# A change to a kernel

A Trainium2 kernel in Tile for eight cores. Each change is traced through the code before it is run; then its result is given, and at the end why.

## The inputs

From the reference program:

~~~python
D_MODEL = 2048
BATCH = 1
SEQ = 512
DEPTH = 1
GRID_W = 64
R_HEADS = 16
R_HEAD_DIM = 64
R_WIDTH = R_HEADS * R_HEAD_DIM
DECAY_LORA = 64
ICLR_LORA = 64
A_Q_HEADS = 16
A_KV_HEADS = 4
A_HEAD_DIM = 64
A_GROUP = A_Q_HEADS // A_KV_HEADS
A_WIDTH = A_Q_HEADS * A_HEAD_DIM
A_KV_WIDTH = A_KV_HEADS * A_HEAD_DIM
AXIS_DIM = A_HEAD_DIM // 2
Q_BLOCK = 128
ROPE_THETA = 10000.0
N_BRANCHES = 2
NORM_EPS = 1e-6
GN_EPS = 64e-5
SHIFT_SIZES = (R_WIDTH, R_WIDTH, R_WIDTH, 2 * DECAY_LORA, 2 * ICLR_LORA)
SHIFT_WIDTH = 3 * R_WIDTH + 2 * DECAY_LORA + 2 * ICLR_LORA
REST_SIZES = (R_WIDTH, A_WIDTH, A_KV_WIDTH, A_KV_WIDTH, A_WIDTH, N_BRANCHES * D_MODEL)
D_IN = SHIFT_WIDTH + 2 * R_WIDTH // 2 * 1 + 2 * A_WIDTH + 2 * A_KV_WIDTH + N_BRANCHES * D_MODEL - R_WIDTH + R_WIDTH // 1 * 0
kernel_name = "hybrid_rwkv7_axial_gqa_gated_block"
_first_inputs = setup_float32
_narrow_inputs = setup_float32
~~~

The reference program's inputs, by name, type and shape, before any split over the cores:

~~~text
x: bfloat16 [1, 512, 2048]
norm_g: bfloat16 [1, 2048]
w_in: bfloat16 [1, 2048, 11008]
shift_mu: bfloat16 [1, 2, 3328]
w0: bfloat16 [1, 2, 1024]
w_up: bfloat16 [1, 2, 64, 1024]
a0: bfloat16 [1, 2, 1024]
a_up: bfloat16 [1, 2, 64, 1024]
k_k: bfloat16 [1, 1024]
k_a: bfloat16 [1, 1024]
r_k: bfloat16 [1, 1024]
gn_w: bfloat16 [1, 1024]
gn_b: bfloat16 [1, 1024]
q_norm_g: bfloat16 [1, 64]
k_norm_g: bfloat16 [1, 64]
w_branch_rwkv: bfloat16 [1, 1024, 2048]
w_branch_attn: bfloat16 [1, 1024, 2048]
w_out: bfloat16 [1, 2048, 2048]
final_norm_g: bfloat16 [2048]
~~~

## The kernel

This version passes the check below. Parts that the changes do not touch are left out, as marked.

~~~python
from contextlib import ExitStack
import numpy as np
import ml_dtypes
import concourse.bass as bass
import concourse.tile as tile
from concourse import mybir
from concourse.masks import make_identity
BF = mybir.dt.bfloat16
F32 = mybir.dt.float32
ACT = mybir.ActivationFunctionType
ALU = mybir.AluOpType
AX = mybir.AxisListType
ALL = ("core_a", "core_b", "hbm")
GROUPS = [list(range(8))]
T, D, KT = 512, 2048, 16
NC4 = 12
KDEC = float(np.exp(-0.5))
def input_shard_spec():
    return {
        "w0": (None, None, ALL),
        "w_up": (None, None, None, ALL),
        "a0": (None, None, ALL),
        "a_up": (None, None, None, ALL),
        "k_k": (None, ALL),
        "k_a": (None, ALL),
        "r_k": (None, ALL),
        "gn_w": (None, ALL),
        "gn_b": (None, ALL),
        "w_branch_rwkv": (None, None, ALL),
        "w_branch_attn": (None, None, ALL),
        "w_out": (None, None, ALL),
        "final_norm_g": (ALL,),
    }
def _constants():
    p = np.arange(128)
    ident = np.eye(128)
    blockones = (p[:, None] // 64 == p[None, :] // 64).astype(np.float64)
    center = ident - blockones / 64.0
    perm = np.zeros((128, 128))
    for i in range(64):
        perm[2 * i + 1, 2 * i] = -1.0
        perm[2 * i, 2 * i + 1] = 1.0
    low = (p[:, None] < 64).astype(np.float64)
    dup = low * (p[:, None] == p[None, :] % 64)
    dperm = np.concatenate([perm[:, 0:64], perm[:, 0:64]], axis=1) * low
    ones64 = low * np.ones((128, 128))
    q = p % 64
    f = np.arange(64)
    masks = []
    for d in range(2):
        before = (q[:, None] < f[None, :]) if d == 0 else (q[:, None] > f[None, :])
        upto = before | (q[:, None] == f[None, :])
        after = (q[:, None] > f[None, :]) if d == 0 else (q[:, None] < f[None, :])
        masks += [-1.0 * before, 1.0 * upto, -1.0 * after]
    eye = (q[:, None] == f[None, :]).astype(np.float64)
    cb = np.concatenate([ident, blockones, center, perm, dup, dperm, ones64] + masks + [eye], axis=1)
    t = np.arange(T)
    freqs = 10000.0 ** (-np.arange(0, 32, 2, dtype=np.float64) / 32.0)
    ang = np.concatenate([(t // 64)[:, None] * freqs, (t % 64)[:, None] * freqs], axis=1)
    pair = q // 2
    cs = np.concatenate([np.cos(ang)[:, pair].T, np.sin(ang)[:, pair].T], axis=1)
    return cb.astype(ml_dtypes.bfloat16), cs.astype(np.float32)
def kernel(tc, ins, outs):
    nc = tc.nc
    V, A, G, PE, SP = nc.vector, nc.scalar, nc.gpsimd, nc.tensor, nc.sync
    x, w_in, out = ins["x"], ins["w_in"], outs[0]
    pid = nc.partition_id()
    cb_np, cs_np = _constants()
    cb_d = nc.inline_tensor(cb_np, name="cbt")
    cs_d = nc.inline_tensor(cs_np, name="cst")
    stack = ExitStack()
    with stack:
        sb = stack.enter_context(tc.sbuf_pool(name="sb", bufs=1))
        mmp = stack.enter_context(tc.psum_pool(name="mm", bufs=2))
        axp = stack.enter_context(tc.psum_pool(name="aux", bufs=4))
        atp = stack.enter_context(tc.psum_pool(name="atp", bufs=2))
        def S(shape, name, dt=BF, tag=None, bufs=None):
            if tag is None:
                return sb.tile(shape, dt, name=name)
            return sb.tile(shape, dt, name=name, tag=tag, bufs=bufs)
        def aux(shape, dt=F32):
            return axp.tile(shape, dt, name="aux", tag="aux")
        def mmt():
            return mmp.tile([128, T], F32, name="mm", tag="mm")
        def att(shape, dt=F32):
            return atp.tile(shape, dt, name="att", tag="att")
        xt = [S([128, D], f"x{i}", tag="c4", bufs=NC4) for i in range(4)]
        prow_g = S([16, 128], "prow_g")
        prow = S([21, 128], "prow")
        mu = ins["shift_mu"]
        ident0 = S([128, 128], "ident0")
        make_identity(nc, ident0[:])
        ET = mybir.EngineType
        phase1 = ExitStack()
        phase1.enter_context(tc.manual_schedule(engines={ET.SP, ET.PE, ET.Activation, ET.DVE}))
        A.preload_act_table_set("natural_log_exp_and_others")
        def after(bi, other):
            tc.add_manual_dep(bi.ins, other.ins.name, mybir.DependencyInfo(
                mybir.DependencyClass.Sync, mybir.DependencyReason.DATA), reason="dma order")
        def ldx(i):
            SP.dma_start(out=xt[i][:], in_=x[0, i * 128:(i + 1) * 128, :])
        def ldmu(i):
            m3 = mu[0, i, 0:3072].rearrange("(j r c) -> j r c", j=3, r=8)
            SP.dma_start(out=prow[3 * i:3 * i + 3, :], in_=m3[:, bass.ds(pid, 1), :].rearrange("j r c -> j (r c)"))
            SP.dma_start(out=prow[6 + 2 * i:8 + 2 * i, :], in_=mu[0, i, 3072:3328].rearrange("(j c) -> j c", j=2))
        ldx(0)
        SP.dma_start(out=prow_g[:], in_=ins["norm_g"][0, :].rearrange("(a p) -> a p", p=128))
        ldx(1)
        ldmu(0)
        ldx(2)
        ldmu(1)
        ldx(3)
        SP.dma_start(out=prow[10:12, :], in_=ins["w0"][0])
        SP.dma_start(out=prow[12:14, :], in_=ins["a0"][0])
        for i, nm in enumerate(["k_k", "k_a", "r_k", "gn_w", "gn_b"]):
            SP.dma_start(out=prow[14 + i:15 + i, :], in_=ins[nm][0:1, :])
        for j, nm in enumerate(["q_norm_g", "k_norm_g"]):
            SP.dma_start(out=prow[19 + j:20 + j, :].rearrange("o (e c) -> o e c", e=2),
                         in_=ins[nm][0:1, :].unsqueeze(1).to_broadcast([1, 2, 64]))
        junk = S([128, 1024], "junk", tag="f2", bufs=9)
        junk2 = S([128, 1024], "junk2", tag="f2", bufs=9)
        gate = [None]
        def loadw(name, parts, eng=SP):
            n = sum(c for _, c in parts)
            t = S([128, KT, n], name, tag="c4", bufs=NC4)
            o = 0
            for col, c in parts:
                bi = eng.dma_start(out=t[:, :, o:o + c],
                                   in_=w_in[0, :, bass.ds(col, c)].rearrange("(k p) c -> p k c", p=128))
                if gate[0] is not None:
                    after(bi, gate[0])
                o += c
            return t
        def load2(name, rows, nk=KT):
            ts = []
            for i in range(nk // 8):
                t = S([128, 8, 256], f"{name}{i}", tag="c4", bufs=NC4)
                bi = SP.dma_start(out=t[:], in_=rows[i * 1024:(i + 1) * 1024].rearrange("(k p) c -> p k c", p=128))
                if gate[0] is not None:
                    after(bi, gate[0])
                ts.append(t)
            return ts
        w_lora = load2("w_lora", w_in[0, :, 3072:3328])
        w_k = loadw("w_k", [(pid * 128 + 1024, 128)])
        upw = S([128, 2, 128], "upw")
        SP.dma_start(out=upw[:, 0, :], in_=ins["w_up"][0].rearrange("d r c -> (d r) c"))
        SP.dma_start(out=upw[:, 1, :], in_=ins["a_up"][0].rearrange("d r c -> (d r) c"))
        w_r = loadw("w_r", [(pid * 128, 128)])
        cb = S([128, cb_np.shape[1]], "cb")
        SP.dma_start(out=cb[:], in_=cb_d[:, :])
        ident, blockones, center, perm = (cb[:, i * 128:(i + 1) * 128] for i in range(4))
        dup, dperm, ones64 = (cb[0:64, i * 128:(i + 1) * 128] for i in range(4, 7))
        m0 = 7 * 128
        maskT = [cb[:, m0 + 192 * d: m0 + 192 * d + 128] for d in range(2)]
        maskN = [cb[:, m0 + 192 * d + 128: m0 + 192 * d + 192] for d in range(2)]
        eye = cb[:, m0 + 384: m0 + 448]
        w_v = loadw("w_v", [(pid * 128 + 2048, 128)])
        epsx = S([128, 1], "epsx", F32)
        V.memset(epsx[:], 1e-6)
        epsgn = S([128, 1], "epsgn", F32)
        V.memset(epsgn[:], 64e-5)
        ln220 = S([128, 1], "ln220", F32)
        V.memset(ln220[:], float(10.0 * np.log(2.0)))
        gT = S([128, 16], "gT", F32)
        pg = aux([128, 16], BF)
        PE.transpose(pg[:], prow_g[:], ident0[0:16, 0:16])
        V.tensor_copy(gT[:], pg[:])
        PADC = 2
        hT = S([128, KT, T + 2 * PADC], "hT", tag="hT", bufs=1)
        G.memset(hT[:, :, 0:PADC], 0.0)
        G.memset(hT[:, :, T + PADC:], 0.0)
        ssx = S([128, 4, 2], "ssx", F32)
        rsx = S([128, 4], "rsx", F32)
        dg = S([128, 4, 128], "dg")
        def stats(i):
            A.activation(junk[:], xt[i][:, 0:1024], ACT.Square, accum_out=ssx[:, i, 0:1])
            V.scalar_tensor_tensor(junk2[:], xt[i][:, 1024:2048], 1.0, xt[i][:, 1024:2048], ALU.mult, ALU.mult, accum_out=ssx[:, i, 1:2])
            V.tensor_tensor(rsx[:, i:i + 1], ssx[:, i, 0:1], ssx[:, i, 1:2], ALU.add)
            A.activation(rsx[:, i:i + 1], rsx[:, i:i + 1], ACT.Ln, scale=1.0 / D, bias=epsx[:])
            A.activation(rsx[:, i:i + 1], rsx[:, i:i + 1], ACT.Exp, scale=-0.5)
            V.tensor_scalar(dg[:, i, :], ident0[:], rsx[:, i:i + 1], None, ALU.mult)
        stats(0)
        for i in range(4):
            lo = PADC + i * 128
            pts = []
            for g in range(4):
                if i % 2 == 0:
                    pt = aux([128, 4, 128])
                else:
                    pt = (mmt() if g < 2 else att([128, T]))[:].rearrange("p (k t) -> p k t", k=4)
                pts.append(pt)
                for k4 in range(4):
                    k = g * 4 + k4
                    PE.matmul(pt[:, k4, :], xt[i][:, k * 128:(k + 1) * 128], dg[:, i, :], start=True, stop=True)
            if i < 3:
                stats(i + 1)
            for g in range(4):
                nv = (4, 4, 2, 0)[g]
                if nv:
                    V.tensor_tensor(hT[:, g * 4:g * 4 + nv, lo:lo + 128], pts[g][:, 0:nv, :],
                                    gT[:, g * 4:g * 4 + nv].unsqueeze(2).to_broadcast([128, nv, 128]), ALU.mult)
                for k4 in range(nv, 4):
                    k = g * 4 + k4
                    A.activation(hT[:, k, lo:lo + 128], pts[g][:, k4, :], ACT.Copy, scale=gT[:, k:k + 1])
        def proj(ps, w, lo, n, c0_=0, cn=128):
            for k in range(KT):
                PE.matmul(ps, w[:, k, c0_:c0_ + cn] if not isinstance(w, list) else w[k // 8][:, k % 8, c0_:c0_ + cn], hT[:, k, PADC + lo:PADC + lo + n], start=(k == 0), stop=(k == KT - 1))
        par = S([128, 21], "par", F32)
        pp = att([128, 22], BF)
        PE.transpose(pp[:, 0:21], prow[:], ident0[0:21, 0:21])
        V.tensor_copy(par[:], pp[:, 0:21])
        def pc(i):
            return par[:, i:i + 1]
        c0 = S([128, 5], "c0", F32)
        V.tensor_tensor(c0[:, 0:3], par[:, 0:3], par[:, 3:6], ALU.add)
        V.tensor_tensor(c0[:, 3:5], par[:, 6:8], par[:, 8:10], ALU.add)
        V.tensor_scalar(c0[:], c0[:], -1.0, 1.0, ALU.mult, ALU.add)
        half = S([128, 6], "half", F32)
        V.tensor_scalar(half[:, 0:4], par[:, 10:14], 0.5, None, ALU.mult)
        V.tensor_scalar(half[:, 4:5], pc(15), 0.5, None, ALU.mult)
        V.tensor_scalar(half[:, 5:6], pc(15), -0.5, 1.0, ALU.mult, ALU.add)
        qg8 = S([128, 1], "qg8", F32)
        V.tensor_scalar(qg8[:], pc(19), 0.125, None, ALU.mult)
        ps_l = aux([128, 2, 66])
        for j in range(2):
            for k in range(KT):
                PE.matmul(ps_l[:, j, :], w_lora[k // 8][:, k % 8, 128 * j:128 * j + 128], hT[:, k, bass.ds(pid * 64 + (PADC - 1), 66)],
                          start=(k == 0), stop=(k == KT - 1))
        lsh = S([128, 2, 64], "lsh", F32)
        lown = S([128, 2, 64], "lown")
        for j in range(2):
            A.activation(lsh[:, j, :], ps_l[:, j, 1:65], ACT.Copy, scale=c0[:, 3 + j:4 + j])
            V.scalar_tensor_tensor(lsh[:, j, :], ps_l[:, j, 0:64], pc(6 + j), lsh[:, j, :], ALU.mult, ALU.add)
            dst = lsh if j == 0 else lown
            V.scalar_tensor_tensor(dst[:, j, :], ps_l[:, j, 2:66], pc(8 + j), lsh[:, j, :], ALU.mult, ALU.add)
        A.activation(lown[:, 0, :], lsh[:, 0, :], ACT.Tanh)
        lall = S([128, 8, 128], "lall")
        oa_all = S([128, 8, T], "oa_all")
        PAT = "R p f -> S p R f"
        with tc.collective(replica_groups=GROUPS, shared_outs=[lall[:], oa_all[:]], sems=2) as cc1:
            cc1.remote_dma_broadcast_einops(lall[:], lown[:].rearrange("p j t -> p (j t)"), remote_sem=cc1.sems[0], repeat=PAT)
            cc1.wait_inc(cc1.sems[0], 16, acquire=[lall[:]])
        smask = [S([128, T], f"smask{d}") for d in range(2)]
        for d in range(2):
            G.memset(smask[d][:], 1.0)
            edge = 0 if d == 0 else 63
            G.memset(smask[d][:].rearrange("p (n t) -> p n t", t=64)[:, :, edge:edge + 1], 0.0)
        sh = [S([128, T], f"sh{j}", F32, tag="f2", bufs=9) for j in range(3)]
        shb = [S([128, T], f"shb{j}") for j in range(3)]
        rb, kb, vb = shb
        v3 = lambda t: t[:].rearrange("p (n t) -> p n t", t=64)
        def shift(j, ps):
            A.activation(sh[j][:], ps[:], ACT.Copy, scale=c0[:, j:j + 1])
            V.scalar_tensor_tensor(sh[j][:, 1:T], ps[:, 0:T - 1], pc(j), sh[j][:, 1:T], ALU.mult, ALU.add)
            V.scalar_tensor_tensor(shb[j][:, 0:T - 1], ps[:, 1:T], pc(3 + j), sh[j][:, 0:T - 1], ALU.mult, ALU.add)
            V.tensor_copy(shb[j][:, T - 1:T], sh[j][:, T - 1:T])
        lws, thas, cums, E1, e2s, ar, bt, kt_, keff = [], [], [], [], [], [], [], [], []
        ps_k = mmt()
        proj(ps_k[:], w_k, 0, T)
        ps_r = mmt()
        proj(ps_r[:, 0:256], w_r, 0, 256)
        pws, pas = [], []
        for d in range(2):
            rows = slice(64 * d, 64 * d + 64)
            pw = aux([128, T])
            gate[0] = PE.matmul(pw[:].rearrange("p (r t) -> p r t", r=8), upw[rows, 0, :], lall[rows, :, 0:64], start=True, stop=True)
            pws.append(pw)
        for d in range(2):
            rows = slice(64 * d, 64 * d + 64)
            pa = aux([128, T])
            PE.matmul(pa[:].rearrange("p (r t) -> p r t", r=8), upw[rows, 1, :], lall[rows, :, 64:128], start=True, stop=True)
            pas.append(pa)
        w_q = loadw("w_q", [(pid * 128 + 4352, 128)])
        kvh = pid // 2
        w_kv = loadw("w_kv", [(kvh * 64 + 5376, 64), (kvh * 64 + 5632, 64)])
        cs = S([128, 2 * T], "cs", F32, tag="PTc", bufs=1)
        after(SP.dma_start(out=cs[:], in_=cs_d[:, :]), gate[0])
        cosT, sinT = cs[:, 0:T], cs[:, T:2 * T]
        shift(1, ps_k)
        for d in range(2):
            lw = S([128, T], f"lw{d}", F32, tag="f2", bufs=9)
            A.activation(lw[:], pws[d][:], ACT.Tanh, scale=0.5, bias=half[:, d:d + 1])
            lws.append(lw)
        ksqr = S([128, T], "ksqr", tag="b1", bufs=8)
        A.activation(ksqr[:], kb[:], ACT.Square, scale=pc(14))
        for d in range(2):
            tha = S([128, T], f"tha{d}", tag="b1", bufs=8)
            A.activation(tha[:], pas[d][:], ACT.Tanh, scale=0.5, bias=half[:, 2 + d:3 + d])
            thas.append(tha)
        inv = [S([128, T], f"inv{i}", F32, tag="f2", bufs=9) for i in range(3)]
        pkk = aux([128, T])
        PE.matmul(pkk[:], blockones, ksqr[:], start=True, stop=True)
        proj(ps_r[:, 256:512], w_r, 256, 256)
        for d in range(2):
            V.tensor_scalar(lws[d][:], lws[d][:], -0.5 * KDEC, -0.5 * KDEC, ALU.mult, ALU.add)
            cum = S([128, T], f"cum{d}", F32, tag="f2", bufs=9)
            if d == 0:
                V.tensor_tensor_scan(cum[:], smask[0][:], lws[d][:], 0.0, ALU.mult, ALU.add)
                V.tensor_scalar(inv[0][:], pkk[:], 1e-24, None, ALU.max)
            else:
                V.tensor_tensor_scan(cum[:, ::-1], smask[1][:, ::-1], lws[d][:, ::-1], 0.0, ALU.mult, ALU.add)
            cums.append(cum)
            e1 = S([128, 8, 65], f"e1{d}")
            G.memset(e1[:, :, 64 * d:64 * d + 1], 1.0)
            E1.append(e1)
            e2s.append(S([128, T], f"e2{d}", tag="b1", bufs=8))
        A.preload_act_table_set("natural_log_exp_and_others")
        A.activation(inv[0][:], inv[0][:], ACT.Ln, scale=float(2.0 ** 20))
        A.activation(inv[0][:], inv[0][:], ACT.Exp, scale=-0.5, bias=ln220[:])
        kkn = S([128, T], "kkn")
        V.scalar_tensor_tensor(kkn[:], kb[:], pc(14), inv[0][:], ALU.mult, ALU.mult)
        for d in range(2):
            o = 1 - d
            A.activation(E1[d][:, :, o:o + 64], v3(cums[d]), ACT.Exp)
            A.activation(e2s[d][:], cums[d][:], ACT.Exp, scale=-1.0)
        ps_v = mmt()
        proj(ps_v[:], w_v, 0, T)
        for d in range(2):
            o = 1 - d
            tha, e1, e2 = thas[d], E1[d], e2s[d]
            inc, exc = e1[:, :, o:o + 64], e1[:, :, 1 - o:65 - o]
            ar_d = S([128, 2, 8, 64], f"ar{d}")
            sg = S([128, T], f"sg{d}", tag="b1", bufs=8)
            V.tensor_scalar(sg[:], tha[:], 0.5, 0.5, ALU.mult, ALU.add)
            bt_d = S([128, T], f"bt{d}")
            V.tensor_tensor(sg[:], sg[:], kkn[:], ALU.mult)
# ... lines 327 to 344 left out
        (wb_r,) = load2("wb_r", ins["w_branch_rwkv"][0], 8)
        w_o = load2("w_o", ins["w_out"][0])
        xo = S([128, 4, 256], "xo")
        after(SP.dma_start(out=xo[:], in_=x[0, :, bass.ds(pid * 256, 256)].rearrange("(i p) c -> p i c", p=128)), gate[0])
        gf = S([128, 256], "gf")
        after(SP.dma_start(out=gf[:], in_=ins["final_norm_g"][:].unsqueeze(0).to_broadcast([128, 256])), gate[0])
# ... lines 351 to 361 left out
        RH = [S([128, 2, 4, 2, 64], f"RH{d}") for d in range(2)]
        btt = [S([128, 4, 128], f"btt{d}") for d in range(2)]
        ktt = [S([128, 4, 128], f"ktt{d}") for d in range(2)]
        def tr4(srcs):
            p_ = aux([128, 4, 128], BF)
            for b in range(4):
                PE.transpose(p_[:, b, :], srcs(b), ident)
            return p_
# ... lines 370 to 377 left out
        AM, KM, NM, XT = [], [], [], []
# ... lines 379 to 461 left out
        for d in range(2):
            WU = WUs[d]
# ... lines 464 to 476 left out
        for d in range(2):
            WU = WUs[d]
# ... lines 479 to 495 left out
        for i in range(1, 7):
            for d in range(2):
                n, nx = orders[d][i], orders[d][i + 1]
                dcol = 64 if d == 0 else 0
                pS = aux([128, 64])
                for h in range(2):
                    PE.matmul(pS[hs(h), :], PTm[d][hs(h), n, :], Sst[d][hs(h), n, :], start=True, stop=True)
                V.scalar_tensor_tensor(Sst[d][:, nx, :], pS[:], E1[d][:, n, dcol:dcol + 1], Qh[d][:, n, :], ALU.mult, ALU.add)
        ps_q = mmt()
        proj(ps_q[:], w_q, 0, T)
        qg = S([128, T], "qg", tag="b1", bufs=8)
        qsq = S([128, T], "qsq", tag="b1", bufs=8)
        A.activation(qsq[:], ps_q[:], ACT.Square)
        A.activation(qg[:], ps_q[:], ACT.Copy, scale=qg8[:])
        ps_kv = mmt()
        proj(ps_kv[:], w_kv, 0, T)
        kg = S([64, T], "kg", tag="b1", bufs=8)
        ksq = S([64, T], "ksq", tag="b1", bufs=8)
        va = S([128, T], "va")
        A.activation(ksq[:], ps_kv[0:64, :], ACT.Square)
        A.activation(kg[:], ps_kv[0:64, :], ACT.Copy, scale=par[0:64, 20:21])
        V.tensor_copy(va[64:128, :], ps_kv[64:128, :])
        for i, (lhs, sq) in ((1, (blockones, qsq)), (2, (ones64, ksq))):
            p_ = att([128, T])
            PE.matmul(p_[:], lhs, sq[:], start=True, stop=True)
            if i == 1:
                A.preload_act_table_set("natural_log_exp_and_others")
# ... lines 523 to 525 left out
        for i, (lhs1, lhs2, src, nm) in enumerate(((None, perm, qg, "q"), (dup, dperm, kg, "k"))):
# ... lines 527 to 547 left out
        PT = S([128, 2, 4, T], "PT", tag="PTc", bufs=1)
        for qt in range(4):
            for e in range(2):
# ... lines 551 to 553 left out
                nm = sb.tile([128, 1], F32, name=f"nm{qt}{e}")
                V.tensor_reduce(nm[:], psc[:], AX.X, ALU.max, negate=True)
                pe_ = S([128, T], f"pe{qt}{e}", tag="pe", bufs=3)
                sm = sb.tile([128, 1], F32, name=f"sm{qt}{e}")
                A.activation(pe_[:], psc[:], ACT.Exp, bias=nm[:], accum_out=sm[:])
                V.reciprocal(sm[:], sm[:])
                V.tensor_scalar(pe_[:], pe_[:], sm[:], None, ALU.mult)
                p_ = att([128, 4, 128], BF)
                for c in range(4):
                    PE.transpose(p_[:, c, :], pe_[:, c * 128:(c + 1) * 128], ident)
                A.copy(PT[:, e, :, qt * 128:(qt + 1) * 128], p_[:])
        zs = S([128, 6, T], "zs")
        for i, (w, c) in enumerate(((w_za, 0), (w_zr, 0), (w_ga, 0), (w_ga, 128), (w_gr, 0), (w_gr, 128))):
            ps = mmt()
            proj(ps[:], w, 0, T, c0_=c)
            if i % 2 == 0:
                A.activation(zs[:, i, :], ps[:], ACT.Copy, scale=0.5)
            else:
                V.tensor_scalar(zs[:, i, :], ps[:], 0.5, None, ALU.mult)
        tz = S([128, 2, T], "tz")
        A.activation(tz[:], zs[:, 0:2, :], ACT.Tanh)
        A.activation(zs[:, 2:6, :], zs[:, 2:6, :], ACT.Tanh)
        for i in range(2):
            V.scalar_tensor_tensor(zs[:, i, :], tz[:, i, :], 1.0, zs[:, i, :], ALU.add, ALU.mult)
        V.tensor_scalar(zs[:, 2:6, :], zs[:, 2:6, :], 0.5, 0.5, ALU.mult, ALU.add)
        sza, szr = zs[:, 0, :], zs[:, 1, :]
        sga, sgr = zs[:, 2:4], zs[:, 4:6]
        po = att([128, T])
        for c in range(4):
            for e in range(2):
                PE.matmul(po[hs(e), :], vat[:, c, :], PT[:, e, c, :], start=(c == 0), stop=(c == 3))
        oa = S([128, T], "oa")
        V.tensor_tensor(oa[:], po[:], sza, ALU.mult)
        cc1.remote_dma_broadcast_einops(oa_all[:], oa[:], remote_sem=cc1.sems[1], repeat=PAT)
        cc1.wait_inc(cc1.sems[1], 16, acquire=[oa_all[:]])
        ma = S([128, 2, T], "ma")
        for m in range(2):
            pm = mmt()
            for k in range(8):
                PE.matmul(pm[:], wb_a[:, k, m * 128:(m + 1) * 128], oa_all[:, k, :], start=(k == 0), stop=(k == 7))
            V.tensor_tensor(ma[:, m, :], pm[:], sga[:, m, :], ALU.mult)
        pO = aux([128, 8, 64])
        for n in range(8):
            for h in range(2):
                ds_ = [d for d in range(2) if not (d == 0 and n == 0) and not (d == 1 and n == 7)]
                for i, d in enumerate(ds_):
                    PE.matmul(pO[hs(h), n, :], Sst[d][hs(h), n, :], Rp[d][hs(h), n, :], start=(i == 0), stop=(i == len(ds_) - 1))
# ... lines 601 to 609 left out
        A.preload_act_table_set("natural_log_exp_and_others")
        A.activation(grs[:], pvr[:], ACT.Ln, scale=1.0 / 64, bias=epsgn[:])
        A.activation(grs[:], grs[:], ACT.Exp, scale=-0.5)
        gnv = S([128, T], "gnv", F32, tag="f2", bufs=9)
        V.tensor_tensor(gnv[:], pcn[:], grs[:], ALU.mult)
        V.scalar_tensor_tensor(gnv[:], gnv[:], pc(17), cvb[:], ALU.mult, ALU.add)
        orr = S([128, T], "orr")
        V.tensor_tensor(orr[:], gnv[:], szr, ALU.mult)
        W2 = 258
        or_all = S([128, 8, T], "or_all", tag="hT", bufs=1)
        mg_all = [S([128, 8, 256], f"mgall{i}", tag="c4", bufs=NC4) for i in range(4)]
        yall = [S([128, 8, W2], f"yall{i}", tag="c4", bufs=NC4) for i in range(4)]
        cc2_cm = tc.collective(replica_groups=GROUPS, shared_outs=[t[:] for t in [or_all] + mg_all + yall], sems=9)
        cc2 = stack.enter_context(cc2_cm)
        def gather2(i, dst, src):
            cc2.remote_dma_broadcast_einops(dst, src, remote_sem=cc2.sems[i], repeat=PAT)
            cc2.wait_inc(cc2.sems[i], 16, acquire=[dst])
        gather2(0, or_all[:], orr[:])
        for i in range(4):
            tok = slice(i * 128, (i + 1) * 128)
            pm = mmt()
            for m in range(2):
                for k in range(8):
                    PE.matmul(pm[:, m * 128:(m + 1) * 128], wb_r[:, k, m * 128:(m + 1) * 128], or_all[:, k, tok], start=(k == 0), stop=(k == 7))
            mr = S([128, 2, 128], f"mr{i}", F32, tag="f2", bufs=9)
            mg = S([128, 2, 128], f"mg{i}")
            V.tensor_tensor(mr[:], pm[:, 0:256].rearrange("p (m t) -> p m t", m=2), sgr[:, :, tok], ALU.mult)
            V.tensor_tensor(mg[:], mr[:], ma[:, :, tok], ALU.add)
            gather2(1 + i, mg_all[i][:], mg[:].rearrange("p m t -> p (m t)"))
        for i in range(4):
            tok = slice(i * 128, (i + 1) * 128)
            py = aux([128, 256])
            for k in range(KT):
                PE.matmul(py[:], mg_all[i][:, k // 2, (k % 2) * 128:(k % 2) * 128 + 128], w_o[k // 8][:, k % 8, :], start=(k == 0), stop=(k == KT - 1))
            y = S([128, 256], f"y{i}", F32, tag="f2", bufs=9)
            ys = S([128, 256], f"ys{i}", F32, tag="f2", bufs=9)
            msg = S([128, W2], f"msg{i}")
            V.tensor_tensor(y[:], py[:], xo[:, i, :], ALU.add)
            sy = S([128, 1], f"sy{i}", F32)
            A.activation(ys[:], y[:], ACT.Square, accum_out=sy[:])
            V.tensor_copy(msg[:, 256:257], sy[:])
            V.tensor_tensor(msg[:, 257:258], sy[:], msg[:, 256:257], ALU.subtract)
            V.tensor_tensor(msg[:, 0:256], y[:], gf[:], ALU.mult)
            gather2(5 + i, yall[i][:], msg[:])
        A.preload_act_table_set("natural_log_exp_and_others")
        for i in range(4):
            tok = slice(i * 128, (i + 1) * 128)
            st = S([128, 1], f"st{i}", F32)
            V.tensor_reduce(st[:], yall[i][:, :, 256:258], AX.XY, ALU.add)
            A.activation(st[:], st[:], ACT.Ln, scale=1.0 / D, bias=epsx[:])
            A.activation(st[:], st[:], ACT.Exp, scale=-0.5)
            fo = S([128, 8, 256], f"fo{i}", tag="c4", bufs=NC4)
            V.tensor_scalar(fo[:], yall[i][:, :, 0:256], st[:], None, ALU.mult)
            SP.dma_start(out=out[0, tok, :].rearrange("p (r c) -> p r c", r=8), in_=fo[:])
~~~

## The check

Each version is built for the chip and then run in the instruction-level simulator with its race detector on. The run must end, and the outputs must be finite and agree with the reference within bounds. A version can fail by a data race, a semaphore race, a deadlock, NaN or inf, wrong values, a read of memory that it has not written, or a refusal by the build. The simulator fills memory that was never written with NaN and refuses most reads of bytes that still belong to an earlier tile. Tile gives a tile its slot at its first write; tiles of one tag take their slots in the order in which the code first writes them, while other ready work may be reordered; a deadlock over slots is found when the kernel is built.

## Change 1, to the kernel above

~~~diff
--- before.py
+++ after.py
@@ -13,7 +13,7 @@
 ALL = ("core_a", "core_b", "hbm")
 GROUPS = [list(range(8))]
 T, D, KT = 512, 2048, 16
-NC4 = 12
+NC4 = 11
 KDEC = float(np.exp(-0.5))
 def input_shard_spec():
     return {
@@ -59,15 +59,18 @@
     ang = np.concatenate([(t // 64)[:, None] * freqs, (t % 64)[:, None] * freqs], axis=1)
     pair = q // 2
     cs = np.concatenate([np.cos(ang)[:, pair].T, np.sin(ang)[:, pair].T], axis=1)
-    return cb.astype(ml_dtypes.bfloat16), cs.astype(np.float32)
+    fl = np.ones((8, 66))
+    fl[0, 64] = fl[7, 65] = 0.0
+    return cb.astype(ml_dtypes.bfloat16), cs.astype(np.float32), fl.astype(np.float32)
 def kernel(tc, ins, outs):
     nc = tc.nc
     V, A, G, PE, SP = nc.vector, nc.scalar, nc.gpsimd, nc.tensor, nc.sync
     x, w_in, out = ins["x"], ins["w_in"], outs[0]
     pid = nc.partition_id()
-    cb_np, cs_np = _constants()
+    cb_np, cs_np, fl_np = _constants()
     cb_d = nc.inline_tensor(cb_np, name="cbt")
     cs_d = nc.inline_tensor(cs_np, name="cst")
+    fl_d = nc.inline_tensor(fl_np, name="flt")
     stack = ExitStack()
     with stack:
         sb = stack.enter_context(tc.sbuf_pool(name="sb", bufs=1))
@@ -84,7 +87,8 @@
             return mmp.tile([128, T], F32, name="mm", tag="mm")
         def att(shape, dt=F32):
             return atp.tile(shape, dt, name="att", tag="att")
-        xt = [S([128, D], f"x{i}", tag="c4", bufs=NC4) for i in range(4)]
+        xw = S([66, D], "xw", tag="c4", bufs=NC4)
+        flag = S([66, 1], "flag", F32)
         prow_g = S([16, 128], "prow_g")
         prow = S([21, 128], "prow")
         mu = ins["shift_mu"]
@@ -93,30 +97,26 @@
         ET = mybir.EngineType
         phase1 = ExitStack()
         phase1.enter_context(tc.manual_schedule(engines={ET.SP, ET.PE, ET.Activation, ET.DVE}))
+        def after(bi, other):
+            tc.add_manual_dep(bi.ins, getattr(other, "ins", other).name, mybir.DependencyInfo(
+                mybir.DependencyClass.Sync, mybir.DependencyReason.DATA), reason="dma order")
+        SP.dma_start(out=xw[0:64, :], in_=x[0, bass.ds(pid * 64, 64), :])
+        SP.dma_start(out=xw[64:65, :], in_=x[0, bass.ds((pid * 64 + (T - 1)) % T, 1), :])
+        SP.dma_start(out=xw[65:66, :], in_=x[0, bass.ds((pid * 64 + 64) % T, 1), :])
+        A.dma_start(out=flag[:], in_=fl_d[bass.ds(pid, 1), :].rearrange("o p -> p o"))
+        A.dma_start(out=prow_g[:], in_=ins["norm_g"][0, :].rearrange("(a p) -> a p", p=128))
+        A.dma_start(out=prow[10:12, :], in_=ins["w0"][0])
+        A.dma_start(out=prow[12:14, :], in_=ins["a0"][0])
         A.preload_act_table_set("natural_log_exp_and_others")
-        def after(bi, other):
-            tc.add_manual_dep(bi.ins, other.ins.name, mybir.DependencyInfo(
-                mybir.DependencyClass.Sync, mybir.DependencyReason.DATA), reason="dma order")
-        def ldx(i):
-            SP.dma_start(out=xt[i][:], in_=x[0, i * 128:(i + 1) * 128, :])
-        def ldmu(i):
+        for i in range(2):
             m3 = mu[0, i, 0:3072].rearrange("(j r c) -> j r c", j=3, r=8)
-            SP.dma_start(out=prow[3 * i:3 * i + 3, :], in_=m3[:, bass.ds(pid, 1), :].rearrange("j r c -> j (r c)"))
-            SP.dma_start(out=prow[6 + 2 * i:8 + 2 * i, :], in_=mu[0, i, 3072:3328].rearrange("(j c) -> j c", j=2))
-        ldx(0)
-        SP.dma_start(out=prow_g[:], in_=ins["norm_g"][0, :].rearrange("(a p) -> a p", p=128))
-        ldx(1)
-        ldmu(0)
-        ldx(2)
-        ldmu(1)
-        ldx(3)
-        SP.dma_start(out=prow[10:12, :], in_=ins["w0"][0])
-        SP.dma_start(out=prow[12:14, :], in_=ins["a0"][0])
+            G.dma_start(out=prow[3 * i:3 * i + 3, :], in_=m3[:, bass.ds(pid, 1), :].rearrange("j r c -> j (r c)"))
+            G.dma_start(out=prow[6 + 2 * i:8 + 2 * i, :], in_=mu[0, i, 3072:3328].rearrange("(j c) -> j c", j=2))
         for i, nm in enumerate(["k_k", "k_a", "r_k", "gn_w", "gn_b"]):
-            SP.dma_start(out=prow[14 + i:15 + i, :], in_=ins[nm][0:1, :])
+            G.dma_start(out=prow[14 + i:15 + i, :], in_=ins[nm][0:1, :])
         for j, nm in enumerate(["q_norm_g", "k_norm_g"]):
-            SP.dma_start(out=prow[19 + j:20 + j, :].rearrange("o (e c) -> o e c", e=2),
-                         in_=ins[nm][0:1, :].unsqueeze(1).to_broadcast([1, 2, 64]))
+            G.dma_start(out=prow[19 + j:20 + j, :].rearrange("o (e c) -> o e c", e=2),
+                        in_=ins[nm][0:1, :].unsqueeze(1).to_broadcast([1, 2, 64]))
         junk = S([128, 1024], "junk", tag="f2", bufs=9)
         junk2 = S([128, 1024], "junk2", tag="f2", bufs=9)
         gate = [None]
@@ -145,16 +145,6 @@
         upw = S([128, 2, 128], "upw")
         SP.dma_start(out=upw[:, 0, :], in_=ins["w_up"][0].rearrange("d r c -> (d r) c"))
         SP.dma_start(out=upw[:, 1, :], in_=ins["a_up"][0].rearrange("d r c -> (d r) c"))
-        w_r = loadw("w_r", [(pid * 128, 128)])
-        cb = S([128, cb_np.shape[1]], "cb")
-        SP.dma_start(out=cb[:], in_=cb_d[:, :])
-        ident, blockones, center, perm = (cb[:, i * 128:(i + 1) * 128] for i in range(4))
-        dup, dperm, ones64 = (cb[0:64, i * 128:(i + 1) * 128] for i in range(4, 7))
-        m0 = 7 * 128
-        maskT = [cb[:, m0 + 192 * d: m0 + 192 * d + 128] for d in range(2)]
-        maskN = [cb[:, m0 + 192 * d + 128: m0 + 192 * d + 192] for d in range(2)]
-        eye = cb[:, m0 + 384: m0 + 448]
-        w_v = loadw("w_v", [(pid * 128 + 2048, 128)])
         epsx = S([128, 1], "epsx", F32)
         V.memset(epsx[:], 1e-6)
         epsgn = S([128, 1], "epsgn", F32)
@@ -165,46 +155,46 @@
         pg = aux([128, 16], BF)
         PE.transpose(pg[:], prow_g[:], ident0[0:16, 0:16])
         V.tensor_copy(gT[:], pg[:])
-        PADC = 2
-        hT = S([128, KT, T + 2 * PADC], "hT", tag="hT", bufs=1)
-        G.memset(hT[:, :, 0:PADC], 0.0)
-        G.memset(hT[:, :, T + PADC:], 0.0)
-        ssx = S([128, 4, 2], "ssx", F32)
-        rsx = S([128, 4], "rsx", F32)
-        dg = S([128, 4, 128], "dg")
-        def stats(i):
-            A.activation(junk[:], xt[i][:, 0:1024], ACT.Square, accum_out=ssx[:, i, 0:1])
-            V.scalar_tensor_tensor(junk2[:], xt[i][:, 1024:2048], 1.0, xt[i][:, 1024:2048], ALU.mult, ALU.mult, accum_out=ssx[:, i, 1:2])
-            V.tensor_tensor(rsx[:, i:i + 1], ssx[:, i, 0:1], ssx[:, i, 1:2], ALU.add)
-            A.activation(rsx[:, i:i + 1], rsx[:, i:i + 1], ACT.Ln, scale=1.0 / D, bias=epsx[:])
-            A.activation(rsx[:, i:i + 1], rsx[:, i:i + 1], ACT.Exp, scale=-0.5)
-            V.tensor_scalar(dg[:, i, :], ident0[:], rsx[:, i:i + 1], None, ALU.mult)
-        stats(0)
-        for i in range(4):
-            lo = PADC + i * 128
-            pts = []
-            for g in range(4):
-                if i % 2 == 0:
-                    pt = aux([128, 4, 128])
-                else:
-                    pt = (mmt() if g < 2 else att([128, T]))[:].rearrange("p (k t) -> p k t", k=4)
-                pts.append(pt)
+        ssx = S([66, 2], "ssx", F32)
+        rsx = S([66, 1], "rsx", F32)
+        dg = S([66, 66], "dg")
+        A.activation(junk[0:66, :], xw[:, 0:1024], ACT.Square, accum_out=ssx[:, 0:1])
+        V.scalar_tensor_tensor(junk2[0:66, :], xw[:, 1024:2048], 1.0, xw[:, 1024:2048], ALU.mult, ALU.mult, accum_out=ssx[:, 1:2])
+        V.tensor_tensor(rsx[:], ssx[:, 0:1], ssx[:, 1:2], ALU.add)
+        A.activation(rsx[:], rsx[:], ACT.Ln, scale=1.0 / D, bias=epsx[0:66, :])
+        A.activation(rsx[:], rsx[:], ACT.Exp, scale=-0.5)
+        V.tensor_scalar(dg[:], ident0[0:66, 0:66], rsx[:], flag[:], ALU.mult, ALU.mult)
+        hown = S([128, KT, 64], "hown")
+        hedge = S([128, KT, 2], "hedge")
+        for g in range(4):
+            pt = aux([128, 4, 66])
+            for k4 in range(4):
+                k = g * 4 + k4
+                PE.matmul(pt[:, k4, :], xw[:, k * 128:(k + 1) * 128], dg[:], start=True, stop=True)
+            gs = slice(g * 4, g * 4 + 4)
+            if g < 3:
+                V.tensor_tensor(hown[:, gs, :], pt[:, :, 0:64], gT[:, gs].unsqueeze(2).to_broadcast([128, 4, 64]), ALU.mult)
+            else:
                 for k4 in range(4):
-                    k = g * 4 + k4
-                    PE.matmul(pt[:, k4, :], xt[i][:, k * 128:(k + 1) * 128], dg[:, i, :], start=True, stop=True)
-            if i < 3:
-                stats(i + 1)
-            for g in range(4):
-                nv = (4, 4, 2, 0)[g]
-                if nv:
-                    V.tensor_tensor(hT[:, g * 4:g * 4 + nv, lo:lo + 128], pts[g][:, 0:nv, :],
-                                    gT[:, g * 4:g * 4 + nv].unsqueeze(2).to_broadcast([128, nv, 128]), ALU.mult)
-                for k4 in range(nv, 4):
-                    k = g * 4 + k4
-                    A.activation(hT[:, k, lo:lo + 128], pts[g][:, k4, :], ACT.Copy, scale=gT[:, k:k + 1])
-        def proj(ps, w, lo, n, c0_=0, cn=128):
+                    A.activation(hown[:, g * 4 + k4, :], pt[:, k4, 0:64], ACT.Copy, scale=gT[:, g * 4 + k4:g * 4 + k4 + 1])
+            V.tensor_tensor(hedge[:, gs, :], pt[:, :, 64:66], gT[:, gs].unsqueeze(2).to_broadcast([128, 4, 2]), ALU.mult)
+        NQ = 4
+        hq = [S([128, 8, KT // NQ, 64], f"hq{i}", tag="hq", bufs=4) for i in range(NQ)]
+        lall = S([128, 8, 128], "lall")
+        oa_all = S([128, 8, T], "oa_all")
+        PAT = "R p f -> S p R f"
+        cc1 = phase1.enter_context(tc.collective(replica_groups=GROUPS, shared_outs=[t[:] for t in hq + [lall, oa_all]], sems=NQ + 2))
+        for q in range(NQ):
+            kq = KT // NQ
+            cc1.remote_dma_broadcast_einops(hq[q][:].rearrange("p r k t -> p r (k t)"),
+                                            hown[:, q * kq:(q + 1) * kq, :].rearrange("p k t -> p (k t)"),
+                                            remote_sem=cc1.sems[q], repeat=PAT)
+            cc1.wait_inc(cc1.sems[q], 16, acquire=[hq[q][:]])
+        def proj(ps, w, r0=0, nr=8, c0_=0, cn=128):
             for k in range(KT):
-                PE.matmul(ps, w[:, k, c0_:c0_ + cn] if not isinstance(w, list) else w[k // 8][:, k % 8, c0_:c0_ + cn], hT[:, k, PADC + lo:PADC + lo + n], start=(k == 0), stop=(k == KT - 1))
+                wk = w[k // 8][:, k % 8, c0_:c0_ + cn] if isinstance(w, list) else w[:, k, c0_:c0_ + cn]
+                PE.matmul(ps.rearrange("p (r t) -> p r t", t=64), wk, hq[k // kq][:, r0:r0 + nr, k % kq, :],
+                          start=(k == 0), stop=(k == KT - 1))
         par = S([128, 21], "par", F32)
         pp = att([128, 22], BF)
         PE.transpose(pp[:, 0:21], prow[:], ident0[0:21, 0:21])
@@ -224,8 +214,11 @@
         ps_l = aux([128, 2, 66])
         for j in range(2):
             for k in range(KT):
-                PE.matmul(ps_l[:, j, :], w_lora[k // 8][:, k % 8, 128 * j:128 * j + 128], hT[:, k, bass.ds(pid * 64 + (PADC - 1), 66)],
-                          start=(k == 0), stop=(k == KT - 1))
+                wk = w_lora[k // 8][:, k % 8, 128 * j:128 * j + 128]
+                PE.matmul(ps_l[:, j, 1:65], wk, hown[:, k, :], start=(k == 0), stop=(k == KT - 1))
+            for k in range(KT):
+                wk = w_lora[k // 8][:, k % 8, 128 * j:128 * j + 128]
+                PE.matmul(ps_l[:, j, 0:66:65], wk, hedge[:, k, :], start=(k == 0), stop=(k == KT - 1))
         lsh = S([128, 2, 64], "lsh", F32)
         lown = S([128, 2, 64], "lown")
         for j in range(2):
@@ -234,12 +227,19 @@
             dst = lsh if j == 0 else lown
             V.scalar_tensor_tensor(dst[:, j, :], ps_l[:, j, 2:66], pc(8 + j), lsh[:, j, :], ALU.mult, ALU.add)
         A.activation(lown[:, 0, :], lsh[:, 0, :], ACT.Tanh)
-        lall = S([128, 8, 128], "lall")
-        oa_all = S([128, 8, T], "oa_all")
-        PAT = "R p f -> S p R f"
-        with tc.collective(replica_groups=GROUPS, shared_outs=[lall[:], oa_all[:]], sems=2) as cc1:
-            cc1.remote_dma_broadcast_einops(lall[:], lown[:].rearrange("p j t -> p (j t)"), remote_sem=cc1.sems[0], repeat=PAT)
-            cc1.wait_inc(cc1.sems[0], 16, acquire=[lall[:]])
+        cc1.remote_dma_broadcast_einops(lall[:], lown[:].rearrange("p j t -> p (j t)"), remote_sem=cc1.sems[NQ], repeat=PAT)
+        cc1.wait_inc(cc1.sems[NQ], 16, acquire=[lall[:]])
+        gate[0] = cc1.last_trigger
+        w_r = loadw("w_r", [(pid * 128, 128)])
+        cb = S([128, cb_np.shape[1]], "cb")
+        SP.dma_start(out=cb[:], in_=cb_d[:, :])
+        ident, blockones, center, perm = (cb[:, i * 128:(i + 1) * 128] for i in range(4))
+        dup, dperm, ones64 = (cb[0:64, i * 128:(i + 1) * 128] for i in range(4, 7))
+        m0 = 7 * 128
+        maskT = [cb[:, m0 + 192 * d: m0 + 192 * d + 128] for d in range(2)]
+        maskN = [cb[:, m0 + 192 * d + 128: m0 + 192 * d + 192] for d in range(2)]
+        eye = cb[:, m0 + 384: m0 + 448]
+        w_v = loadw("w_v", [(pid * 128 + 2048, 128)])
         smask = [S([128, T], f"smask{d}") for d in range(2)]
         for d in range(2):
             G.memset(smask[d][:], 1.0)
@@ -256,14 +256,14 @@
             V.tensor_copy(shb[j][:, T - 1:T], sh[j][:, T - 1:T])
         lws, thas, cums, E1, e2s, ar, bt, kt_, keff = [], [], [], [], [], [], [], [], []
         ps_k = mmt()
-        proj(ps_k[:], w_k, 0, T)
+        proj(ps_k[:], w_k)
         ps_r = mmt()
-        proj(ps_r[:, 0:256], w_r, 0, 256)
+        proj(ps_r[:, 0:256], w_r, 0, 4)
         pws, pas = [], []
         for d in range(2):
             rows = slice(64 * d, 64 * d + 64)
             pw = aux([128, T])
-            gate[0] = PE.matmul(pw[:].rearrange("p (r t) -> p r t", r=8), upw[rows, 0, :], lall[rows, :, 0:64], start=True, stop=True)
+            PE.matmul(pw[:].rearrange("p (r t) -> p r t", r=8), upw[rows, 0, :], lall[rows, :, 0:64], start=True, stop=True)
             pws.append(pw)
         for d in range(2):
             rows = slice(64 * d, 64 * d + 64)
@@ -290,7 +290,7 @@
         inv = [S([128, T], f"inv{i}", F32, tag="f2", bufs=9) for i in range(3)]
         pkk = aux([128, T])
         PE.matmul(pkk[:], blockones, ksqr[:], start=True, stop=True)
-        proj(ps_r[:, 256:512], w_r, 256, 256)
+        proj(ps_r[:, 256:512], w_r, 4, 4)
         for d in range(2):
             V.tensor_scalar(lws[d][:], lws[d][:], -0.5 * KDEC, -0.5 * KDEC, ALU.mult, ALU.add)
             cum = S([128, T], f"cum{d}", F32, tag="f2", bufs=9)
@@ -314,7 +314,7 @@
             A.activation(E1[d][:, :, o:o + 64], v3(cums[d]), ACT.Exp)
             A.activation(e2s[d][:], cums[d][:], ACT.Exp, scale=-1.0)
         ps_v = mmt()
-        proj(ps_v[:], w_v, 0, T)
+        proj(ps_v[:], w_v)
         for d in range(2):
             o = 1 - d
             tha, e1, e2 = thas[d], E1[d], e2s[d]
@@ -502,13 +502,13 @@
                     PE.matmul(pS[hs(h), :], PTm[d][hs(h), n, :], Sst[d][hs(h), n, :], start=True, stop=True)
                 V.scalar_tensor_tensor(Sst[d][:, nx, :], pS[:], E1[d][:, n, dcol:dcol + 1], Qh[d][:, n, :], ALU.mult, ALU.add)
         ps_q = mmt()
-        proj(ps_q[:], w_q, 0, T)
+        proj(ps_q[:], w_q)
         qg = S([128, T], "qg", tag="b1", bufs=8)
         qsq = S([128, T], "qsq", tag="b1", bufs=8)
         A.activation(qsq[:], ps_q[:], ACT.Square)
         A.activation(qg[:], ps_q[:], ACT.Copy, scale=qg8[:])
         ps_kv = mmt()
-        proj(ps_kv[:], w_kv, 0, T)
+        proj(ps_kv[:], w_kv)
         kg = S([64, T], "kg", tag="b1", bufs=8)
         ksq = S([64, T], "ksq", tag="b1", bufs=8)
         va = S([128, T], "va")
@@ -565,7 +565,7 @@
         zs = S([128, 6, T], "zs")
         for i, (w, c) in enumerate(((w_za, 0), (w_zr, 0), (w_ga, 0), (w_ga, 128), (w_gr, 0), (w_gr, 128))):
             ps = mmt()
-            proj(ps[:], w, 0, T, c0_=c)
+            proj(ps[:], w, c0_=c)
             if i % 2 == 0:
                 A.activation(zs[:, i, :], ps[:], ACT.Copy, scale=0.5)
             else:
@@ -584,8 +584,8 @@
                 PE.matmul(po[hs(e), :], vat[:, c, :], PT[:, e, c, :], start=(c == 0), stop=(c == 3))
         oa = S([128, T], "oa")
         V.tensor_tensor(oa[:], po[:], sza, ALU.mult)
-        cc1.remote_dma_broadcast_einops(oa_all[:], oa[:], remote_sem=cc1.sems[1], repeat=PAT)
-        cc1.wait_inc(cc1.sems[1], 16, acquire=[oa_all[:]])
+        cc1.remote_dma_broadcast_einops(oa_all[:], oa[:], remote_sem=cc1.sems[NQ + 1], repeat=PAT)
+        cc1.wait_inc(cc1.sems[NQ + 1], 16, acquire=[oa_all[:]])
         ma = S([128, 2, T], "ma")
         for m in range(2):
             pm = mmt()
@@ -616,26 +616,27 @@
         orr = S([128, T], "orr")
         V.tensor_tensor(orr[:], gnv[:], szr, ALU.mult)
         W2 = 258
-        or_all = S([128, 8, T], "or_all", tag="hT", bufs=1)
+        or_all = [S([128, 8, 256], f"or_all{i}", tag="c4", bufs=NC4) for i in range(2)]
         mg_all = [S([128, 8, 256], f"mgall{i}", tag="c4", bufs=NC4) for i in range(4)]
-        yall = [S([128, 8, W2], f"yall{i}", tag="c4", bufs=NC4) for i in range(4)]
-        cc2_cm = tc.collective(replica_groups=GROUPS, shared_outs=[t[:] for t in [or_all] + mg_all + yall], sems=9)
+        yall = [S([128, 8, W2], f"yall{i}", tag="hq", bufs=4) for i in range(4)]
+        cc2_cm = tc.collective(replica_groups=GROUPS, shared_outs=[t[:] for t in or_all + mg_all + yall], sems=10)
         cc2 = stack.enter_context(cc2_cm)
         def gather2(i, dst, src):
             cc2.remote_dma_broadcast_einops(dst, src, remote_sem=cc2.sems[i], repeat=PAT)
             cc2.wait_inc(cc2.sems[i], 16, acquire=[dst])
-        gather2(0, or_all[:], orr[:])
+        for i in range(2):
+            gather2(i, or_all[i][:], orr[:, i * 256:(i + 1) * 256])
         for i in range(4):
             tok = slice(i * 128, (i + 1) * 128)
             pm = mmt()
             for m in range(2):
                 for k in range(8):
-                    PE.matmul(pm[:, m * 128:(m + 1) * 128], wb_r[:, k, m * 128:(m + 1) * 128], or_all[:, k, tok], start=(k == 0), stop=(k == 7))
+                    PE.matmul(pm[:, m * 128:(m + 1) * 128], wb_r[:, k, m * 128:(m + 1) * 128], or_all[i // 2][:, k, (i % 2) * 128:(i % 2) * 128 + 128], start=(k == 0), stop=(k == 7))
             mr = S([128, 2, 128], f"mr{i}", F32, tag="f2", bufs=9)
             mg = S([128, 2, 128], f"mg{i}")
             V.tensor_tensor(mr[:], pm[:, 0:256].rearrange("p (m t) -> p m t", m=2), sgr[:, :, tok], ALU.mult)
             V.tensor_tensor(mg[:], mr[:], ma[:, :, tok], ALU.add)
-            gather2(1 + i, mg_all[i][:], mg[:].rearrange("p m t -> p (m t)"))
+            gather2(2 + i, mg_all[i][:], mg[:].rearrange("p m t -> p (m t)"))
         for i in range(4):
             tok = slice(i * 128, (i + 1) * 128)
             py = aux([128, 256])
@@ -650,7 +651,7 @@
             V.tensor_copy(msg[:, 256:257], sy[:])
             V.tensor_tensor(msg[:, 257:258], sy[:], msg[:, 256:257], ALU.subtract)
             V.tensor_tensor(msg[:, 0:256], y[:], gf[:], ALU.mult)
-            gather2(5 + i, yall[i][:], msg[:])
+            gather2(6 + i, yall[i][:], msg[:])
         A.preload_act_table_set("natural_log_exp_and_others")
         for i in range(4):
             tok = slice(i * 128, (i + 1) * 128)
~~~

### Trace

1. The hunks in diff order.
- `NC4` goes from 12 to 11.
- `fl` and `flt` are a new 8x66 fp32 table.
- Four `xt` tiles become one `xw` [66, 2048] in tag c4, plus `flag`.
- `after` accepts an instruction object. Parameter loads move to the ACT and Pool queues.
- `w_r`, `cb` and `w_v` move below the lall broadcast.
- `hT` and its padding memsets go. `hown`, `hedge`, `hq0..3` (tag hq, 4 slots) and an earlier `cc1` with 6 semaphores come in. `proj` takes core ranges.
- `ps_l` is built from two groups per j. `gate[0]` becomes `cc1.last_trigger`.
- `or_all` becomes two c4 tiles, `yall` moves to tag hq, and cc2 has 10 semaphores.

2. Row loads. On core 0, `(pid * 64 + (T - 1)) % T` is 511. On core 3 it is 703 % 512 = 191, the token before 192. On core 7 the other index, `(pid * 64 + 64) % T`, is 0. Every read is in range. The wrapped rows on cores 0 and 7 are not real neighbours, but `fl[0, 64] = fl[7, 65] = 0.0` multiplies them away through `flag`. All 66 rows of `xw` and all 66 entries of `flag` are written before use.

3. Is every row of `prow` still written? i=0 covers 0:3 and 6:8, and i=1 covers 3:6 and 8:10. ACT covers 10:14. The Pool loop covers 14 to 18, then 19 and 20. That is all 21. The loads ran on SP before, where no cast is possible, so none is needed now. The consumer is `PE.transpose(pp[:, 0:21], prow[:], ...)`, a tracked tile read, so completion comes through semaphores and not queue order.

4. Normalisation. `V.tensor_scalar(dg[:], ident0[0:66, 0:66], rsx[:], flag[:], ...)` has two pointer scalars. The Trainium skill (DVE scalar operands) says that they must share a dtype, and both are F32. All operands start at partition 0. The matmul has K=66, M=128, N=66. `pt` is 4*66*4 = 1056 bytes, inside one bank. Each of its four matmuls is a complete group on its own columns, so the next start flag clears bits and no needed data.

5. For g=3, ACT reads columns 0:64 of `pt` and DVE reads 64:66 of the same bank. Is this a collision? Tile serialises a same-bank pair of two engines within a tensor, so they are ordered. For g=0..2, DVE does both. `hown` and `hedge` are written for all 16 k. Aux slots: `pg` takes one, `pt` four, and the last `pt` reuses that of `pg` after `V.tensor_copy(gT[:], pg[:])`, which precedes it in code and depends on nothing later.

6. `ps_l`. For j=0, 16 matmuls go to columns 1:65 and then 16 go to `0:66:65`, which is columns 0 and 65. Does the second start destroy the first group? The Trainium skill's PSUM page says that first_mm clears has_written bits over the bank, not data, and the first group has already had its last accumulation at k=15. j=1 starts after both are finished. Only sequential groups exist, so all 2*66 columns are right. Column 0 takes `hedge[..., 0]` (row 64, previous token) and 65 takes the next, matching the old window that began at `pid * 64 + 1` in the padded tile.

7. First collective. For q=0, the destination `hq[0]` viewed as [128, 8, 256] receives `hown[:, 0:4, :]` viewed as [128, 256]; q=3 sends 12:16. Semaphores 0 to 3, then `NQ` = 4 for lall and 5 for oa_all, make six, each used once with a wait of 16. One semaphore per transfer means no foreign increment can fill a wait. The source needs both the DVE and ACT writes only for q=3, and these are tile dependencies. `hq` slots are first used here, so nothing old is overwritten.

8. `proj`. `kq` is 4 from the printed loop. At k=0 the operand is `hq[0][:, 0:8, 0, :]`, at k=7 `hq[1][..., 3, :]`, at k=15 `hq[3][..., 3, :]`. Output columns r*64+t are global tokens because core r owns 64r onward. `proj(ps_r[:, 0:256], w_r, 0, 4)` covers tokens 0 to 255, and the later call with 4, 4 covers the rest; N is 256 and 512, one bank. No printed line rebinds `kq`; omitted lines cannot be checked.

9. The collective is now entered on `phase1`, and where that stack closes is left out. The old code already issued the oa_all broadcast after its `with` block had ended, so use after closing is no new demand. `cc1.last_trigger` is read right after the lall broadcast was issued, so it names that trigger or an earlier one. Can it wait on `w_r`? The trigger needs `lown`, which needs `w_lora`, `hown` and `par`, and none needs `w_r`, `cb` or `w_v`. Up to that point only `ident0` is used as identity. No cycle arises on SP.

10. Slots of c4. `xw`, two `w_lora`, `w_k`, `w_r`, `w_v`, `w_q`, `w_kv` are 8. The omitted lines load `w_za`, `w_zr`, `w_ga`, `w_gr` and `wb_a`; by their use as 256-wide lists that is probably 7 tiles. `wb_r` and `w_o` add 3, giving 18. Tile 11 waits for `xw`, tile 12 for `w_lora0`, and tile 17 (`w_o1`) for `w_q`. `w_q` is read in `proj(ps_q[:], w_q)`, which does not depend on `w_o`. `xo` and `gf` are behind it in the code, but both are consumed only at the end. This closes as a delay, with the exact omitted order unseen.

11. At cc2 the live tiles are `wb_r` and two `w_o`, plus 2 `or_all` and 4 `mg_all`: 9 of 11, 10 if `wb_a` is still held. The four `fo` come after `or_all` and `wb_r` are finished, so they find slots. `yall` needs the four `hq` slots; the last readers are the `w_gr` projections of `zs`, which need nothing from cc2. Could a peer write `yall` while this core still reads `hq`? All are named in `shared_outs`, so their acquisition depends on release, as `or_all` over `hT` did in the old form.

12. cc2 indices: 0 and 1 for `or_all`, 2 to 5 for `mg_all`, 6 to 9 for `yall`, matching `sems=10`. Token tile 3 reads `or_all[1][:, k, 128:256]`, which is tokens 384 to 511 of `orr[:, 256:512]`. Correct.

13. Space. c4 falls from 12*4128 to 11*4096 bytes, down 4480. hq at 4*4128 equals the former 16512 of `hT`. `hown` adds 2048 and `hedge` 64, and `dg` shrinks by 892. The total falls.

14. Nothing printed fails. The riskiest new access is the remote write of `yall` into the slots of `hq`, closed by its place in `shared_outs=[t[:] for t in or_all + mg_all + yall]` after the last `proj`. The remaining risk is a slot deadlock through the unseen load order and the unseen close of `phase1`. The forecast is that the version should pass.

Verdict before the run: it passes the check (chance of passing: 77 in 100).

### Result

The version passed the check.

## Why change 1 passed

A near version deadlocked:

~~~text
concourse.bass_interp.DeadlockException: Deadlock detected!
Tile yall1_1994 (needed by I-1997, InstRemoteDMABroadcastHostgenTriggerAnt from kernel.py::623) is waiting for a slot of tag 'c4' of pool 'sb' (bufs=11); only 10 of that tag's slots are held (by mgall0_1989, mgall1_1990, mgall2_1991, mgall3_1992, or_all0_1987, or_all1_1988, w_o0_505, w_o1_507, wb_r0_503, yall0_1993).
Tile yall2_1995 (needed by I-1997, InstRemoteDMABroadcastHostgenTriggerAnt from kernel.py::623) is waiting for a slot of tag 'c4' of pool 'sb' (bufs=11); only 10 of that tag's slots are held (by mgall0_1989, mgall1_1990, mgall2_1991, mgall3_1992, or_all0_1987, or_all1_1988, w_o0_505, w_o1_507, wb_r0_503, yall0_1993).
[cut]
~~~

From that version to this one:

~~~diff
--- before.py
+++ after.py
@@ -180,5 +180,5 @@
             V.tensor_tensor(hedge[:, gs, :], pt[:, :, 64:66], gT[:, gs].unsqueeze(2).to_broadcast([128, 4, 2]), ALU.mult)
         NQ = 4
-        hq = [S([128, 8, KT // NQ, 64], f"hq{i}") for i in range(NQ)]
+        hq = [S([128, 8, KT // NQ, 64], f"hq{i}", tag="hq", bufs=4) for i in range(NQ)]
         lall = S([128, 8, 128], "lall")
         oa_all = S([128, 8, T], "oa_all")
@@ -619,5 +619,5 @@
         or_all = [S([128, 8, 256], f"or_all{i}", tag="c4", bufs=NC4) for i in range(2)]
         mg_all = [S([128, 8, 256], f"mgall{i}", tag="c4", bufs=NC4) for i in range(4)]
-        yall = [S([128, 8, W2], f"yall{i}", tag="c4", bufs=NC4) for i in range(4)]
+        yall = [S([128, 8, W2], f"yall{i}", tag="hq", bufs=4) for i in range(4)]
         cc2_cm = tc.collective(replica_groups=GROUPS, shared_outs=[t[:] for t in or_all + mg_all + yall], sems=10)
         cc2 = stack.enter_context(cc2_cm)
~~~

The likeliest break was the slot count at `cc2`. By the message, one trigger, I-1997, needs both `yall1` and `yall2`. So the `shared_outs` buffers must hold slots together before that broadcast, while `wb_r` and `w_o` stay held because their readers come after it.

In the near version, tag c4 then had to hold one `wb_r`, two `w_o`, two `or_all`, four `mg_all` and four `yall`. That is 13 tiles in 11 slots. The message names ten of them as held, `yall0` among them, with `yall1` and `yall2` waiting. It does not say why the eleventh slot was not used, but 13 exceeds 11 either way.

`yall = [S([128, 8, W2], f"yall{i}", tag="hq", bufs=4) for i in range(4)]` leaves nine in c4. The four `hq` slots are free by then: their last readers, the `proj` calls that fill `zs`, need nothing from `cc2`. The first hunk's `tag="hq", bufs=4` makes those slots shareable.

The earlier kernel kept `or_all` in `hT`, so c4 held 11 tiles in `NC4 = 12` slots. The deciding rule, that all the slots are needed at once, comes from the message; the counts come from the code.

The trace in hindsight. The forecast was right. Step 11 decided it: nine tiles in 11 c4 slots, with `yall` in the four `hq` slots that the `zs` projections free. The recounts agree, among them 18 c4 tiles under step 10's guess and 49536 to 45056 bytes for c4. One sentence of step 7 was false: no `hown` source needs both engines' writes. By `if g < 3`, DVE alone writes the parts of `hown` sent for q=0 to 2, and ACT alone writes `hown[:, 12:16, :]`, sent for q=3; DVE's writes for g=3 go to `hedge`, which is not sent. The verdict did not depend on it, since these are tile dependencies either way.

Step 10 guessed at the left-out loads ("probably 7 tiles"), and steps 8 and 9 leaned on unseen lines for `kq` and the close of `phase1`. Step 11 took the protection of `hq` against a peer's early write from `shared_outs`, without a line showing the handshake. The pass settles those doubts for the build and the simulator's race detector. A chip was not run.

To carry over. When a change lowers a tag's slot count or moves collective outputs between tags, add up all outputs of that tag listed in one `shared_outs` together with every tile of that tag that is first written before the first broadcast and whose last reader comes after it, and compare the sum with `bufs`.
